# A change to a kernel

A Trainium2 kernel in raw Bass. Each change is traced through the code before it is run; then its result is given, and at the end why.

## The inputs

From the reference program:

~~~python
D_MODEL = 2048
BATCH = 1
SEQ = 256
DEPTH = 1
GRID_W = 64
CTX_LEN = 256
EPS = 1e-6
M_HEADS = 8
M_HEAD_DIM = 128
M_WIDTH = M_HEADS * M_HEAD_DIM
M_CHUNK = 128
CONV_K = 5
F_BIAS_LO = 3.0
F_BIAS_HI = 6.0
A_HEADS = 8
A_HALF_DIM = 64
A_V_DIM = 2 * A_HALF_DIM
A_WIDTH = A_HEADS * A_V_DIM
Q_BLOCK = 128
ROPE_BASE = 10000.0
P_HEADS = 8
N_KEYS = 128
N_EXPERTS = N_KEYS * N_KEYS
P_KEY_DIM = 256
P_TOPK = 16
TOKEN_BLOCK = 128
IN_SIZES = (M_WIDTH, M_WIDTH, M_WIDTH, M_WIDTH, 4 * M_HEADS, A_WIDTH, A_WIDTH, A_WIDTH, D_MODEL, D_MODEL)
P_IN = sum(IN_SIZES)
GATE_OFFSET = 4 * M_WIDTH
DEPTH_2 = 2
GLA_HEADS = 4
GLA_DK = D_MODEL // 16
GLA_DV = D_MODEL // 8
GLA_LOWRANK = 16
GLA_TAU = 16.0
GLA_CHUNK = 64
FOX_HEADS = 8
FOX_DH = D_MODEL // 16
FOX_W = FOX_HEADS * FOX_DH
FOX_BLOCK = 128
S5_WIDTH = D_MODEL
S5_GROUP_CH = 16
S5_GROUPS = S5_WIDTH // S5_GROUP_CH
S5_STATE = 64
N_EVEN = (DEPTH_2 + 1) // 2
N_ODD = DEPTH_2 // 2
AB_IN = sum(AB_SIZES)
def setup_inputs(seed=0):
    out = dict(first_inputs(seed))
    for name, value in second_inputs(seed + 1).items():
        if name != "x":
            out[name + "_2"] = value
    return out
def setup_inputs(seed=0):
    import zlib
    import numpy as np
    out = dict(_drawn_inputs(seed))
    spreads = {}
    factors = {'norm1_w': 8.0,
     'conv_b': 8.0,
     'm_norm_w': 8.0,
     'lambdas': 5.681,
     'a_norm_w': 8.0,
     'norm2_w': 8.0,
     'w_pq': 2.993,
     'expert_u': 3.36,
     'expert_v': 2.983,
     'ab_norm_g_2': 6.401,
     'gla_alpha_b_2': 37.712,
     'gla_head_g_2': 47.542,
     'fox_f_b_2': 5.645,
     'c_norm_g_2': 47.564,
     's5_lambda_re_2': 64.0,
     's5_lambda_im_2': 41.736,
     's5_log_step_2': 44.0,
     's5_b_re_2': 58.272,
     's5_b_im_2': 58.856,
     's5_c_re_2': 58.496,
     's5_c_im_2': 58.936,
     'glu_b_2': 64.0,
     'final_norm_g_2': 31.779}
    for name, (base, spread) in spreads.items():
        noise = np.random.default_rng([zlib.crc32(name.encode()), seed]).standard_normal(out[name].shape)
        drawn = base * np.exp(spread * noise) if base else spread * noise
        out[name] = jnp.asarray(drawn.astype(out[name].dtype))
    for name, factor in factors.items():
        out[name] = (out[name] * factor).astype(out[name].dtype)
    return out
~~~

## The kernel

This version passes the check below. Parts that the changes do not touch are left out, as marked.

~~~python
import itertools
import math
from contextlib import ExitStack, contextmanager
import numpy as np
import concourse.bass as bass
from concourse import mybir
F32 = mybir.dt.float32
U32 = mybir.dt.uint32
F32R = mybir.dt.float32r
ALU = mybir.AluOpType
ACT = mybir.ActivationFunctionType
AX = mybir.AxisListType
P = 128
D = 2048
KT = D // P
T = 256
IT = T // P
# ... lines 18 to 25 left out
        self.before = None
# ... lines 27 to 29 left out
        def sem(name):
            mine.append(stack.enter_context(self.nc.semaphore(name)))
            return mine[-1]
# ... lines 33 to 41 left out
        self.before = (stack, mine)
class Chain:
    def __init__(self, eng, sem):
        self.eng, self.sem, self.n, self.turn = eng, sem, 0, 0
    def __call__(self, ins):
        ins.then_inc(self.sem, 1)
        self.n += 1
        self.eng.wait_ge(self.sem, self.turn + self.n)
# ... lines 50 to 56 left out
    cut = ap[:, bass.ds(i, 1)] if len(ap.shape) == 2 else ap[:, bass.ds(i, 1), :]
# ... lines 58 to 63 left out
class Operand:
# ... lines 65 to 67 left out
    def cast(self, act, q):
        k = slice(4 * q, 4 * q + 4)
        self.nc.scalar.activation(fast(self.high[:, k, :]), self.source[:, k, :], ACT.Copy).then_inc(self.high_done, 1)
    def subtract(self, dve, q):
        k = slice(4 * q, 4 * q + 4)
# ... lines 73 to 148 left out
def stream(st, nc, name, w, segments, buffers, banks, hooks=None, small=()):
# ... lines 150 to 158 left out
    with st.stage() as (block, sem):
        unit_in = [sem(f"{name}_unit_in{s}") for s in range(slots)]
        topped, split_done, units_used = sem(f"{name}_topped"), sem(f"{name}_split_done"), sem(f"{name}_units_used")
        small_in, chain = sem(f"{name}_small_in"), sem(f"{name}_chain")
# ... lines 163 to 170 left out
        def _(sp):
            for dst, src in small:
                sp.dma_start(dst, src).then_inc(small_in, 16)
# ... lines 174 to 179 left out
        def _(pe):
            hooks.pe_start(pe)
            if small:
                pe.wait_ge(small_in, 16 * len(small))
            before = None
            for seg in segments:
# ... lines 186 to 192 left out
                if seg["kind"] == "fm":
                    def body(i, seg=seg, u0=u0, ready=ready, bank_free=bank_free):
                        for s in range(RING):
                            bank_free(pe, i, s)
                            parts = 2 if seg.get("halves") else 1
                            for k in range(KT):
# ... lines 199 to 204 left out
                                n = seg["cols"] // parts
# ... lines 206 to 251 left out
        def empty(eng, u, seg, n, link):
            eng.wait_ge(units_used, 2 * u + 2)
            if seg["kind"] == "fm":
                if seg["begun"]:
                    eng.wait_ge(seg["begun"], n + 1)
                seg["evac"](eng, n, banks[n % RING][:, 0:seg["cols"]], link).then_inc(seg["free"], 1)
# ... lines 258 to 262 left out
        def _(act):
# ... lines 264 to 275 left out
            if small:
                act.wait_ge(small_in, 16 * len(small))
# ... lines 278 to 291 left out
        def _(dve):
# ... lines 293 to 303 left out
            if small:
                dve.wait_ge(small_in, 16 * len(small))
# ... lines 306 to 316 left out
H = 8
MW = 1024
CTX = 256
def first_gates_and_modulation(st, nc, t, hT, parts, ring, banks, modc, c_silu, gate_rows, con):
    with ExitStack() as own, st.stage() as (block, sem):
# ... lines 322 to 324 left out
        rows = sb("mod_rows", [P, 2, 512])
# ... lines 326 to 337 left out
        small_in, x_in = sem("mod_small_in"), sem("mod_x_in")
# ... lines 339 to 341 left out
        silu_done, rows_done, turned = sem("mod_silu_done"), sem("mod_rows_done"), sem("mod_turned")
        mean_done, root_done, chain = sem("mod_mean_done"), sem("mod_root_done"), sem("mod_chain")
        @block.sync
        def _(sp):
            sp.dma_start(c2[:, :, :], t["c2"]).then_inc(small_in, 16)
            sp.dma_start(w1[:, :], t["norm1_w"]).then_inc(small_in, 16)
            sp.dma_start(bm[:, :], t["b_mod"][:, 0:32]).then_inc(small_in, 16)
            sp.dma_start(wg[:, :, :], t["w_gate"]).then_inc(small_in, 16)
            sp.dma_start(bg[:, :], t["b_gate"]).then_inc(small_in, 16)
# ... lines 351 to 358 left out
        def _(act):
            act.wait_ge(small_in, 80)
# ... lines 361 to 369 left out
            for g in range(2):
                nc.scalar.activation(rows[:, g, :], banks[g][:, :], ACT.Copy).then_inc(rows_done, 1)
            act.wait_ge(gain_done, 1)
            for k in range(KT):
                for s, cols in enumerate((slice(CTX, 512), slice(0, CTX))):
                    nc.scalar.activation(hT[:, k, cols], hT[:, k, cols], ACT.Identity, scale=gain[:, k, s:s + 1], bias=modc[:, k, s:s + 1]).then_inc(h_done, 1)
# ... lines 376 to 378 left out
        def _(pe):
# ... lines 380 to 390 left out
            for g in range(2):
                pe.wait_ge(rows_done, g + 1)
# ... lines 393 to 402 left out
        def _(dve):
            link = Chain(dve, chain)
            nc.vector.memset(c_wide[:, :, :], 0.0).then_inc(wide_zeroed, 1)
            dve.wait_ge(small_in, 80)
# ... lines 407 to 432 left out
class ModulationSums:
    def __init__(self, nc, t, con, groups, base, rows, acc, c_silu, modc2, first, found, product):
        self.nc, self.t, self.con, self.rows_in, self.groups, self.base = nc, t, con, con["mod_rows_in"], groups, base
        self.rows, self.acc, self.c_silu, self.found, self.product = rows, acc, c_silu, found, product
        self.count = KT * len(groups)
        self.cols = modc2[:, first * KT:(first + len(groups)) * KT]
        self.n = 0
    def bind(self, sem):
        self.summed, self.zeroed, self.row_done = sem(f"mod_summed{self.base}"), sem(f"mod_zeroed{self.base}"), sem(f"mod_row_done{self.base}")
        self.multiplied, self.picked = sem(f"mod_multiplied{self.base}"), sem(f"mod_picked{self.base}")
    def loads(self, gp):
        self.nc.gpsimd.memset(self.acc, 0.0).then_inc(self.zeroed, 1)
# ... lines 445 to 450 left out
    def add_row(self, dve):
# ... lines 452 to 454 left out
        if n == 0:
            dve.wait_ge(self.zeroed, 1)
# ... lines 457 to 474 left out
    def add_bias(self, dve):
        dve.wait_ge(self.picked, self.count // 4)
        self.nc.vector.tensor_tensor(self.cols, self.cols, self.found, ALU.add).then_inc(self.picked, 1)
    def done(self, eng):
        eng.wait_ge(self.picked, self.count // 4 + 1)
class FirstChain(Hooks):
    uses_gp = True
    AT_V = 2 * KT
    def __init__(self, nc, t, sums, brow, banks, b, cols, con):
        self.nc, self.t, self.sums, self.brow, self.banks, self.con = nc, t, sums, brow, banks, con
        self.q, self.k, self.ones_of_v, self.cols = b["q"], b["k"], b["v"][:, :, :, P:P + 1], cols
        self.given, self.rows = b["gate_rows"], b["gate_rows"][0:8, :].rearrange("p (d t) -> p d t", d=2)
# ... lines 487 to 508 left out
    def sp_step(self, sp, h):
        if h == 6:
            for dst, src in ((self.taps, "conv_w"), (self.conv_b, "conv_b"), (self.cos, "c_cos"), (self.sin, "c_sin"), (self.perm, "c_perm")):
                sp.dma_start(dst, self.t[src]).then_inc(self.rope_in, 16)
# ... lines 513 to 549 left out
    def act_step(self, act, u):
# ... lines 551 to 563 left out
        if u == KT - 1:
            act.wait_ge(self.cols_done, 1)
            nc.scalar.activation(self.cols[:, 0:96], self.banks[4][:, 0:96], ACT.Copy).then_inc(self.cols_out, 1)
# ... lines 567 to 589 left out
        nc, link, banks = self.nc, self.link, self.banks
# ... lines 591 to 621 left out
    def convolve(self, dve, lane):
# ... lines 623 to 634 left out
        for tap in (0, 1, 3, 4):
            o = tap - 2
            to, of = slice(max(0, -o), T - max(0, o)), slice(max(0, o), T - max(0, -o))
# ... lines 638 to 672 left out
def first_projection(st, nc, t, hp, buffers, banks, c_silu, acc, rows, modc2, b, cols, con):
    with ExitStack() as own:
# ... lines 675 to 690 left out
        stream(st, nc, "in", t["w_in"], [
            dict(kind="fm", n=16, cols=512, on="vector", both=lambda k: hp[:, :, k, CTX:], begin=q_begin, evac=q_out),
            dict(kind="fm", n=16, cols=512, rhs=lambda s, k: hp[:, s, k, :], evac=k_out),
            *(dict(kind="tm", n=1, tiles=4, on="vector", lhs=rows_of(0), evac=lambda dve, _, tile, psum, c=c: v_out(dve, c, tile, psum)) for c in range(4)),
            dict(kind="tm", n=2, tiles=2, on="vector", lhs=rows_of(CTX), evac=z_out),
        ], buffers, banks, FirstChain(nc, t, sums, brow, banks, b, cols, con),
            small=[(bias[:, :], t["b_in"]), (modc2[:, 0:2 * KT], t["b_mod"][:, 2 * KT:4 * KT])])
def mlstm(st, nc, t, banks, b, g, hm, con):
    with ExitStack() as own, st.stage() as (block, sem):
        def sb(name, shape):
            return own.enter_context(nc.sbuf_tensor(name, shape, F32))
        mask = sb("ml_mask", [P, 2, 2, T])
# ... lines 703 to 707 left out
        small_in, scores, bent = sem("ml_small_in"), sem("ml_scores"), sem("ml_masked_done")
        exps, weighted, values, out_done = sem("ml_exps"), sem("ml_weighted"), sem("ml_values"), sem("ml_out_done")
        chain = sem("ml_chain")
        def G(h):
# ... lines 712 to 715 left out
        def _(sp):
            sp.dma_start(mask[:, :, :, :], t["c_mmask"]).then_inc(small_in, 16)
            sp.dma_start(sel[:, :, :], t["c_sel"]).then_inc(small_in, 16)
        @block.tensor
        def _(pe):
            pe.wait_ge(small_in, 32)
            def score(h):
                if h >= 2:
                    pe.wait_ge(weighted, 4 * (h - 1))
                for j in range(4):
                    nc.tensor.matmul(S(h, j), b["k"][:, h, j * P:(j + 1) * P], b["q"][:, h, :], start=True, stop=True)
                nc.tensor.matmul(G(h)[:, :], sel[:, h, :], g["rows"][:, :, :].rearrange("p d t -> p (d t)"), start=True, stop=True).then_inc(scores, 1)
            def value(h):
                pe.wait_ge(weighted, 4 * (h + 1))
                if h >= 1:
                    pe.wait_ge(out_done, h)
                for d in range(2):
                    for i in range(IT):
                        for j in range(4):
                            mm = nc.tensor.matmul(banks[6 + d][:, i * 256:i * 256 + P + 1], decay[:, h % 2, j, d, i * P:(i + 1) * P],
                                                  b["v"][:, j, h, :], start=(j == 0), stop=(j == 3))
                mm.then_inc(values, 1)
            score(0)
            score(1)
            for h in range(H):
                if h + 2 < H:
                    score(h + 2)
                value(h)
        @block.scalar
        def _(act):
            for h in range(H):
# ... lines 747 to 749 left out
                for j in range(4):
                    for d in range(2):
                        src = G(h)[:, d * T:(d + 1) * T] if j < 2 else masked[:, h % 2, j - 2, d, :]
                        c = (4 * d + j) * 8 + h
                        nc.scalar.activation(decay[:, h % 2, j, d, :], src, ACT.Exp, bias=g["cols"][:, c:c + 1]).then_inc(exps, 1)
        @block.vector
        def _(dve):
            link = Chain(dve, chain)
            dve.wait_ge(small_in, 32)
            def bend(h):
# ... lines 760 to 762 left out
                for j in range(2):
                    nc.vector.tensor_tensor(masked[:, h % 2, j, :, :], G(h)[:, :].rearrange("p (d t) -> p d t", d=2), mask[:, j, :, :], ALU.add).then_inc(bent, 1)
# ... lines 765 to 769 left out
            def finish(h):
# ... lines 771 to 774 left out
                link(nc.vector.tensor_tensor(den[:, :], den[:, :], g["cols"][:, 64 + h:96:8], ALU.max))
# ... lines 776 to 793 left out
def differential_attention(st, nc, t, banks, b, oa, con):
    with ExitStack() as own, st.stage() as (block, sem):
# ... lines 796 to 805 left out
        small_in, scores, maxed, exps = sem("da_small_in"), sem("da_scores"), sem("da_maxed"), sem("da_exps")
        mixed, turned, turned_out, values, out_done = sem("da_mixed"), sem("da_turned"), sem("da_turned_out"), sem("da_values"), sem("da_out_done")
        lam_sum, lam_exp, chain = sem("da_lam_sum"), sem("da_lam_exp"), sem("da_chain")
        N = H * IT
        scale = 64.0 ** -0.5
        @block.sync
        def _(sp):
            sp.dma_start(lam4[:, :, :], t["lambdas"]).then_inc(small_in, 16)
        @block.tensor
        def _(pe):
            def score(n):
                h, i = divmod(n, IT)
                if n >= 2:
                    pe.wait_ge(exps, 2 * (n - 1))
                for m in range(2):
                    r = slice(64 * m, 64 * m + 64)
                    mm = nc.tensor.matmul(banks[2 * (n % 2) + m][:, :], b["q"][r, 8 + h, i * P:(i + 1) * P], b["k"][r, 8 + h, :], start=True, stop=True)
                mm.then_inc(scores, 1)
            def turn(n):
                pe.wait_ge(mixed, n + 1)
                if n >= 2:
                    pe.wait_ge(turned_out, n - 1)
                for j in range(4):
                    mm = nc.tensor.transpose(banks[4 + n % 2][:, j * P:(j + 1) * P], probs[:, n % 2, 0, j * P:(j + 1) * P], con["ident"])
                mm.then_inc(turned, 1)
            def value(n):
                h, i = divmod(n, IT)
                pe.wait_ge(turned_out, n + 1)
                if n >= 2:
                    pe.wait_ge(out_done, n - 1)
                for j in range(4):
                    mm = nc.tensor.matmul(banks[6 + n % 2][:, 0:P], pT[:, n % 2, j * P:(j + 1) * P], b["v"][:, j, 8 + h, 0:P], start=(j == 0), stop=(j == 3))
                mm.then_inc(values, 1)
            score(0)
            score(1)
            for n in range(N):
                turn(n)
                if n + 2 < N:
                    score(n + 2)
                if n >= 1:
                    value(n - 1)
            value(N - 1)
        @block.scalar
        def _(act):
            act.wait_ge(lam_sum, 2)
            nc.scalar.activation(lam2[:, :], lam2[:, :], ACT.Exp).then_inc(lam_exp, 1)
            for n in range(N + 1):
                if n < N:
# ... lines 854 to 865 left out
        def _(dve):
            link = Chain(dve, chain)
            dve.wait_ge(small_in, 16)
# ... lines 869 to 893 left out
            for n in range(N):
                if n + 1 < N:
# ... lines 896 to 899 left out
            keep(N - 2)
            keep(N - 1)
# ... lines 902 to 909 left out
def mixer_heads_out(st, nc, t, banks, hm, z, oa, yT, con):
    with ExitStack() as own, st.stage() as (block, sem):
# ... lines 912 to 917 left out
        small_in, squared, mean_done, root_done = sem("mo_small_in"), sem("mo_squared"), sem("mo_mean_done"), sem("mo_root_done")
        sig_done, d_done, m_done, chain, gchain = sem("mo_sig_done"), sem("mo_d_done"), sem("mo_m_done"), sem("mo_chain"), sem("mo_gchain")
        turned, emptied, inv_done = sem("mo_turned"), sem("mo_emptied"), sem("mo_inv_done")
        src = (hm, oa)
        @block.sync
        def _(sp):
            sp.dma_start(wm[:, :], t["m_norm_w"]).then_inc(small_in, 16)
            sp.dma_start(wa[:, :], t["a_norm_w"]).then_inc(small_in, 16)
# ... lines 926 to 936 left out
        def _(dve):
# ... lines 938 to 945 left out
            dve.wait_ge(small_in, 32)
# ... lines 947 to 953 left out
        def _(gp):
            link = Chain(gp, gchain)
            gp.wait_ge(small_in, 32)
# ... lines 957 to 970 left out
class RowNorm:
    def __init__(self, nc, name, bank, src, dst, gain, con, root, squares, gain_of=None, shift=None):
        self.nc, self.name, self.bank, self.src, self.dst, self.gain = nc, name, bank, src, dst, gain
# ... lines 974 to 990 left out
    def dve_scale(self, dve, q):
        for k in range(4 * q, 4 * q + 4):
            self.nc.vector.scalar_tensor_tensor(out=self.dst[:, k, :], in0=self.src[:, k, :], scalar=self.gain[:, k:k + 1], in1=self.root,
                                                op0=ALU.mult, op1=ALU.mult).then_inc(self.scaled, 1)
    def act_shift(self, act, q):
        act.wait_ge(self.scaled, 4 * q + 4)
        if self.shift is not None:
            for k in range(4 * q, 4 * q + 4):
                self.nc.scalar.activation(self.dst[:, k, :], self.dst[:, k, :], ACT.Identity, bias=self.shift[:, k:k + 1]).then_inc(self.shifted, 1)
            act.wait_ge(self.shifted, 4 * q + 4)
class TwofoldNorm(RowNorm):
    def __init__(self, nc, name, banks, src, dst, first_gain, gain, con, roots, weighed):
        super().__init__(nc, name, banks[0], src, dst, gain, con, roots[:, 0, :], dst[:, 0, :])
# ... lines 1004 to 1013 left out
    def act_squares(self, act):
        self.nc.scalar.activation(self.dst[:, 0:4, :], self.src[:, 0:4, :], ACT.Square).then_inc(self.squared, 1)
# ... lines 1016 to 1020 left out
    def dve_root(self, dve):
        nc, link, x2 = self.nc, Chain(dve, self.chain), self.dst
# ... lines 1023 to 1048 left out
        self.nc, self.name, self.src, self.total, self.squares = nc, name, src, total, squares
# ... lines 1050 to 1163 left out
class QueryChain(SplitFirst):
# ... lines 1165 to 1168 left out
    def bind(self, sem, segments):
# ... lines 1170 to 1173 left out
        segments[1]["lead"] = self.score
# ... lines 1175 to 1178 left out
    def score(self, pe):
        pe.wait_ge(self.keys_in, 32)
        pe.wait_ge(self.q_free, RING + 2)
        for tile in range(IT):
            for f in range(2):
                mm = self.nc.tensor.matmul(self.bank[:, (2 * tile + f) * P:(2 * tile + f + 1) * P], self.q[:, f, tile * P:(tile + 1) * P], self.keys[:, f, :],
                                           start=True, stop=True)
        mm.then_inc(self.scored, 1)
# ... lines 1187 to 1201 left out
def peer_experts(st, nc, t, banks, h2, q, keys, vb, h2tm, selection, idxs, gates, con, xT, g2):
    SLOTS = 8
    N = E8 * IT
# ... lines 1205 to 1214 left out
    with st.stage() as (block, sem):
        u_used, v_used, staged_done, passed = sem("pe_u_used"), sem("pe_v_used"), sem("pe_staged_done"), sem("pe_passed")
        gelu_done, weights_done, diag_done, zeroed = sem("pe_gelu_done"), sem("pe_weights_done"), sem("pe_diag_done"), sem("pe_zeroed")
# ... lines 1218 to 1221 left out
        LAST = (N - 1) * TOPK
        by_pe, by_dve = (0, 2, 4, 6, 8, 10, 12, 15), (1, 3, 5, 7, 9, 11, 13, 14)
        ytm = h2tm
        def last_row(eng, e):
            if e < SLOTS:
                eng.wait_ge(v_in[e], (N - 1) * 32 + 16)
                return vb[:, e, :]
            eng.wait_ge(u_in[e - SLOTS], N * 32 + 16)
            return ub[:, e - SLOTS, :]
        @block.gpsimd
        def _(gp):
# ... lines 1233 to 1269 left out
            step(N - 1, E8 - 1, 0, 0, u=False)
        @block.vector
        def _(dve):
# ... lines 1273 to 1285 left out
            for tile in range(IT):
                dve.wait_ge(h_out, 4 * tile + 4)
                step(tile, 0, tile)
                if tile == 0:
                    dve.wait_ge(scores_out, E8 - 1)
                    for b in range(8):
                        nc.vector.memset(banks[b][:, :], 0.0).then_inc(zeroed, 1)
# ... lines 1293 to 1297 left out
            for tile in range(IT):
                step(N - 2 + tile, E8 - 1, tile)
            dve.wait_ge(weights_done, N)
            dve.wait_ge(u_used, N * TOPK)
# ... lines 1302 to 1319 left out
            for b in range(4):
                part = slice(b * 512, (b + 1) * 512)
# ... lines 1322 to 1326 left out
        def _(act):
# ... lines 1328 to 1353 left out
            gelu(N - 2, 0)
            diagonals(N - 2, 0)
            gelu(N - 1, 1)
            act.wait_ge(weights_done, N)
# ... lines 1358 to 1364 left out
        def _(pe):
# ... lines 1366 to 1376 left out
            pe.wait_ge(zeroed, 8)
# ... lines 1378 to 1389 left out
            step(N - 2, E8 - 1, 0)
            def turn(tile, parts, done):
                for b in parts:
                    pe.wait_ge(done, b + 1)
                    for f in range(4 * b, 4 * b + 4):
                        mm = nc.tensor.transpose(banks[4 * tile + b][:, (f % 4) * P:(f % 4 + 1) * P], ytm[:, tile, f * P:(f + 1) * P], con["ident"])
                    mm.then_inc(turned, 1)
            for k, e in enumerate(by_pe):
# ... lines 1398 to 1403 left out
                if e in (6, 8):
                    turn(0, (0, 1) if e == 6 else (2, 3), copied)
            turn(1, range(4), joined)
    own.close()
G = 4
SUB = 16
NB = T // SUB
# ... lines 1411 to 1414 left out
        self.nc, self.h, self.banks, self.small, self.la, self.fr = nc, source, banks, small, la, fr
# ... lines 1416 to 1476 left out
            self.link(nc.vector.tensor_single_scalar(fx[:, 0, :], fx[:, 0, :], 0.0, ALU.min))
            self.link(nc.vector.tensor_tensor(fx[:, 0, :], fx[:, 0, :], fx[:, 1, :], ALU.subtract))
            self.link(nc.vector.tensor_tensor_scan(fr[:, 0, :], ones[0:8, :], fx[:, 0, :], 0.0, ALU.mult, ALU.add))
            self.link(nc.vector.tensor_single_scalar(fr[:, 1, :], fr[:, 0, :], -1.0, ALU.mult))
def gla_and_fox(st, nc, t, banks, qk, v, la, o, fr, of, con):
    with ExitStack() as own, st.stage() as (block, sem):
        def sb(name, shape):
            return own.enter_context(nc.sbuf_tensor(name, shape, F32))
        place = sb("ga_place", [P, SUB, P])
        diag_mask = sb("ga_diag_mask", [P, P])
        dq = sb("ga_dq", [P, G, T])
        qd = sb("ga_qd", [P, G, T])
        kd = sb("ga_kd", [P, 3, G, T])
        pair = sb("ga_pair", [P, 3, G * NB, SUB])
        at = sb("ga_at", [P, 2, G, T])
        small_in, dq_in, dq_out, q_done = sem("ga_small_in"), sem("ga_dq_in"), sem("ga_dq_out"), sem("ga_q_done")
        kexp, kdone, kused = sem("ga_kexp"), sem("ga_kdone"), sem("ga_kused")
        diff, pexp, pdone, pused = sem("ga_diff"), sem("ga_pexp"), sem("ga_pdone"), sem("ga_pused")
        chain, gchain, at_done, values, inner = sem("ga_chain"), sem("ga_gchain"), sem("ga_at_done"), sem("ga_values"), sem("ga_inner")
        zeroed = sem("ga_zeroed")
        q, k = qk[:, 0:4, :], qk[:, 4:8, :]
        mask = sb("fx_mask", [P, IT, T])
        pairs = sb("fx_pair", [40, 8, T])
        rows = sb("fx_rows", [40, T])
        minus = sb("fx_minus", [40, T])
        s = sb("fx_scores", [P, 2, T])
        mx = sb("fx_max", [P, 2, 2])
        sums = sb("fx_sums", [P, 2])
# ... lines 1505 to 1510 stand in the diff
        score_of = lambda n: banks[6][:, 0:wide(n)]
        turn_of = lambda n: banks[7][:, 0:wide(n)]
# ... lines 1513 to 1522 stand in the diff
                act.wait_ge(diff, j + 1)
                nc.scalar.activation(pair[:, j % 3, :, j:SUB], pair[:, j % 3, :, j:SUB], ACT.Exp).then_inc(pexp, 1)
            def exponential(n):
                act.wait_ge(maxed, n + 1)
                nc.scalar.activation(s[:, n % 2, 0:wide(n)], s[:, n % 2, 0:wide(n)], ACT.Exp, bias=mx[:, n % 2, 1:2], accum_out=sums[:, n % 2:n % 2 + 1]).then_inc(exps, 1)
            def put_turned(n):
                act.wait_ge(turned, n + 1)
                if n >= 2:
                    act.wait_ge(fx_values, n - 1)
                nc.scalar.activation(pT[:, n % 2, 0:wide(n)], turn_of(n), ACT.Copy).then_inc(turned_out, 1)
            act.wait_ge(dq_in, 2)
            nc.scalar.activation(dq[:, :, :], dq[:, :, :], ACT.Exp).then_inc(dq_out, 1)
            pair_exponential(0)
            for m in range(1, NB):
                j = m - 1
                exponential(j)
                pair_exponential(j + 1)
                if m >= 4:
                    act.wait_ge(kused, m - 3)
                for h in range(G):
                    ins = nc.scalar.activation(kd[:, m % 3, h, 0:SUB * m], la[:, h, 0:SUB * m], ACT.Exp, scale=-1.0, bias=la[:, h, SUB * m - 1:SUB * m])
                    ins.then_inc(kexp, 1)
                put_turned(j)
            exponential(N - 1)
            put_turned(N - 1)
        @block.gpsimd
        def _(gp):
            gp_la = la[:, :, :].rearrange("p g (m s) -> p g m s", s=SUB)
            d4 = dq[:, :, :].rearrange("p g (m s) -> p g m s", s=SUB)
            nc.gpsimd.tensor_copy(d4[:, :, 0, :], gp_la[:, :, 0, :]).then_inc(dq_in, 1)
            for h in range(G):
                ins = nc.gpsimd.tensor_tensor(d4[:, h, 1:, :], gp_la[:, h, 1:, :], gp_la[:, h, 0:NB - 1, SUB - 1:SUB].broadcast_to([P, NB - 1, SUB]), ALU.subtract)
                ins.then_inc(gchain, 1)
            gp.wait_ge(gchain, G)
            gp.sem_inc(dq_in, 1)
            gp.wait_ge(dq_out, 1)
            nc.gpsimd.tensor_tensor(qd[:, :, :], q, dq[:, :, :], ALU.mult).then_inc(q_done, 1)
            for m in range(1, NB):
                gp.wait_ge(kexp, G * m)
                nc.gpsimd.tensor_tensor(kd[:, m % 3, :, 0:SUB * m], kd[:, m % 3, :, 0:SUB * m], k[:, :, 0:SUB * m], ALU.mult).then_inc(kdone, 1)
        @block.vector
        def _(dve):
            link = Chain(dve, chain)
            flat = lambda a: a.rearrange("p g (m s) -> p (g m) s", s=SUB)
            b3, q3, k3 = flat(la[:, :, :]), flat(q), flat(k)
            def difference(j):
                if j >= 3:
                    dve.wait_ge(pused, j - 2)
                n = SUB - j
                nc.vector.tensor_tensor(pair[:, j % 3, :, j:SUB], b3[:, :, j:SUB], b3[:, :, j:j + 1].broadcast_to([P, G * NB, n]), ALU.subtract).then_inc(diff, 1)
            def products(j):
                n = SUB - j
                dve.wait_ge(pexp, j + 1)
                link(nc.vector.tensor_tensor(pair[:, j % 3, :, j:SUB], pair[:, j % 3, :, j:SUB], q3[:, :, j:SUB], ALU.mult))
                nc.vector.tensor_tensor(pair[:, j % 3, :, j:SUB], pair[:, j % 3, :, j:SUB], k3[:, :, j:j + 1].broadcast_to([P, G * NB, n]), ALU.mult).then_inc(pdone, 1)
            fx_link = Chain(dve, fx_chain)
            def maxima(n):
                i, w = n % IT, wide(n)
                dve.wait_ge(scores, n + 1)
                if n >= 2:
                    dve.wait_ge(turned, n - 1)
                fx_link(nc.vector.scalar_tensor_tensor(out=s[:, n % 2, 0:w], in0=score_of(n), scalar=scale, in1=mask[:, i, 0:w], op0=ALU.mult, op1=ALU.add))
                fx_link(nc.vector.reduce_max(mx[:, n % 2, 0:1], s[:, n % 2, 0:w], axis=AX.X))
                nc.vector.tensor_single_scalar(mx[:, n % 2, 1:2], mx[:, n % 2, 0:1], -1.0, ALU.mult).then_inc(maxed, 1)
            def normalise(n):
                w = wide(n)
                dve.wait_ge(exps, n + 1)
                fx_link(nc.vector.reciprocal(sums[:, n % 2:n % 2 + 1], sums[:, n % 2:n % 2 + 1]))
                nc.vector.tensor_scalar(s[:, n % 2, 0:w], s[:, n % 2, 0:w], sums[:, n % 2:n % 2 + 1], None, ALU.mult).then_inc(normed, 1)
            def keep(n):
# ... lines 1593 to 1618 stand in the diff
                    heads = banks[g2][:, :].rearrange("p (g t) -> p g t", g=2)
                    own_half = slice(jt * P, (jt + 1) * P)
                    link(nc.vector.tensor_tensor(at[:, jt, 2 * g2:2 * g2 + 2, own_half], heads[:, :, own_half],
                                                 diag_mask[:, :].unsqueeze(1).broadcast_to([P, 2, P]), ALU.mult))
            dve.wait_ge(kused, NB - 1)
            for jt in range(2):
                for g2 in range(2):
                    between = banks[2 + 2 * jt + g2][:, :].rearrange("p (g t) -> p g t", g=2)
                    own_half = slice(jt * P, (jt + 1) * P)
                    dst = at[:, jt, 2 * g2:2 * g2 + 2, own_half]
                    link(nc.vector.tensor_tensor(dst, dst, between[:, :, own_half], ALU.add))
                    if jt == 0:
                        link(nc.vector.tensor_copy(at[:, 0, 2 * g2:2 * g2 + 2, P:T], between[:, :, P:T]))
            dve.sem_inc(at_done, 1)
            for i in range(IT):
                for g2 in range(2):
                    dve.wait_ge(values, 2 * i + g2 + 1)
                    link(nc.vector.tensor_single_scalar(o[:, i, 2 * g2:2 * g2 + 2, :], banks[g2][:, :].rearrange("p (g d) -> p g d", g=2), float(P) ** -0.5, ALU.mult))
                dve.sem_inc(inner, 1)
        @block.tensor
        def _(pe):
            def score(n):
                h, i = divmod(n, IT)
                w = wide(n)
                if n >= 1:
                    pe.wait_ge(maxed, n)
                nc.tensor.matmul(score_of(n), qk[:, 8 + h, i * P:(i + 1) * P], qk[:, 16 + h, 0:w], start=True, stop=False, skip_group_check=True)
                nc.tensor.matmul(score_of(n), rows[:, i * P:(i + 1) * P], pairs[:, h, 0:w], start=False, stop=True, skip_group_check=True).then_inc(scores, 1)
            def turn(n):
                pe.wait_ge(normed, n + 1)
                if n >= 1:
                    pe.wait_ge(out_done, n)
                for j in range(n % IT + 1):
                    mm = nc.tensor.transpose(turn_of(n)[:, j * P:(j + 1) * P], s[:, n % 2, j * P:(j + 1) * P], con["ident"])
                mm.then_inc(turned, 1)
            def value(n):
                h, i = divmod(n, IT)
                pe.wait_ge(turned_out, n + 1)
# ... lines 1657 to 1689 stand in the diff
                if i:
                    pe.wait_ge(inner, i)
                for h in range(G):
                    out = banks[h // 2][:, (h % 2) * 256:(h % 2 + 1) * 256]
                    for jt in range(i + 1):
                        mm = nc.tensor.matmul(out, at[:, jt, h, i * P:(i + 1) * P], v[:, jt, h * 256:(h + 1) * 256], start=(jt == 0), stop=(jt == i))
                    if h % 2:
                        mm.then_inc(values, 1)
def ab_heads_out(st, nc, t, banks, og, of, gates, mixed, con):
    with ExitStack() as own, st.stage() as (block, sem):
        def sb(name, shape):
            return own.enter_context(nc.sbuf_tensor(name, shape, F32))
        wg = sb("ao_w", [P, 1024])
        sq = sb("ao_sq", [P, IT * G, 256])
        ms = sb("ao_ms", [P, IT * G])
        small_in, squared, mean_done, root_done = sem("ao_small_in"), sem("ao_squared"), sem("ao_mean_done"), sem("ao_root_done")
        g_done, f_done, chain, turned, emptied = sem("ao_g_done"), sem("ao_f_done"), sem("ao_chain"), sem("ao_turned"), sem("ao_emptied")
        o3 = og[:, :, :, :].rearrange("p i g d -> p (i g) d")
        rows = og[:, :, :, :].rearrange("p i g d -> p i (g d)")
        frows = of[:, :, :, :].rearrange("p i h d -> p i (h d)")
        @block.sync
        def _(sp):
            sp.dma_start(wg[:, :], t["head_g"]).then_inc(small_in, 16)
        @block.scalar
        def _(act):
            nc.scalar.activation(sq[:, :, :], o3, ACT.Square).then_inc(squared, 1)
            act.wait_ge(mean_done, 1)
            nc.scalar.activation(ms[:, :], ms[:, :], ACT.Sqrt).then_inc(root_done, 1)
# ... lines 1718 to 1724 left out
        def _(dve):
# ... lines 1726 to 1731 left out
            link(nc.vector.tensor_tensor(o3, o3, ms[:, :].unsqueeze(2).broadcast_to([P, IT * G, 256]), ALU.mult))
            dve.wait_ge(small_in, 16)
# ... lines 1734 to 1749 left out
def layer_ab(st, nc, t, banks, con, xT, tables):
    with ExitStack() as own:
# ... lines 1752 to 1759 left out
        la = sb("ab_log_sums", [P, G, T], heads)
        fr = sb("ab_forget_rows", [8, 2, T], heads)
        with ExitStack() as s2:
# ... lines 1763 to 1765 left out
            stream(st, nc, "ab", t["w_ab"], [
                dict(kind="fm", n=4, cols=512, on="vector", both=lambda k: both[:, :, k, :], **ends(nc, qk)),
                dict(kind="fm", n=20, cols=512, on="vector", both=lambda k: both[:, :, k, :], **ends(nc, qk[:, 4:24, :])),
# ... lines 1769 to 1774 left out
        og = sb("ab_og", [P, IT, G, 256], heads)
# ... lines 1776 to 1781 left out
        stream(st, nc, "ab_out", t["w_ab_out"], [dict(kind="fm", n=16, cols=512, on="vector", both=lambda k: both_out[:, :, k, :], evac=add_to(nc, xT))],
               stream_buffers(sb, "ab_out", own), banks,
               SplitAndStep(nc, t, "ab_out", h3, *out, tables, sb, RunningSquares(nc, "n4", xT, con["row_total"], sb("n4_squares", [P, 4, T]))))
PAIRS = 64
STEP = 4
NQ = 4
QP = PAIRS // NQ
# ... lines 1789 to 1794 left out
class SplitAndStep(SplitFirst):
# ... lines 1796 to 1807 left out
    def bind(self, sem, segments):
        super().bind(sem, segments)
        self.row_squares.bind(sem, segments[0]["free"])
        self.small_in, self.chain, self.step_done, self.arg_done = sem("sp_small_in"), sem("sp_chain"), sem("sp_step"), sem("sp_arg")
        self.mag_done, self.trig_done, self.inverse, self.gp_chain = sem("sp_mag"), sem("sp_trig"), sem("sp_inverse"), sem("sp_gp_chain")
    def sp_step(self, sp, h):
        if h == 3:
            for dst, src in ((self.lr, "s5_lr"), (self.li, "s5_li"), (self.ls, "s5_ls")):
                sp.dma_start(dst[:, :], self.t[src]).then_inc(self.small_in, 16)
    def act_step(self, act, u):
        self.row_squares.act_step(act, u)
        nc = self.nc
        if u == 1:
            act.wait_ge(self.small_in, 48)
# ... lines 1822 to 1832 left out
    def dve_step(self, dve, u):
# ... lines 1834 to 1836 left out
        if u == 1:
            dve.wait_ge(self.small_in, 48)
# ... lines 1839 to 1856 left out
    def gp(self, gp):
# ... lines 1858 to 1870 left out
        def swing(out, value):
            link(nc.gpsimd.tensor_single_scalar(out[:, 0], value[:, 1], -1.0, ALU.mult))
            link(nc.gpsimd.tensor_copy(out[:, 1], value[:, 1]))
# ... lines 1874 to 1922 left out
class S5Rows:
    C = 16
    def __init__(self, nc, sb, tables, spare):
# ... lines 1926 to 1930 left out
        self.own_group = [(slice(64 * k, 64 * k + 64), slice(self.C * k, self.C * k + self.C)) for k in range(2)]
    def product(self, eng, link, q, steps, table, rows, out, op):
        C = self.C
        p1, p2 = self.b1[:, :, 0:steps, :], self.b2[:, :, 0:steps, :]
        for n0 in range(0, QP, QP // 2):
            here, pairs = slice(n0, n0 + QP // 2), slice(q * QP + n0, q * QP + n0 + QP // 2)
            for p, (k, n) in zip((p1, p2), rows):
                row = self.raw[q % 2][:, here, k, :].unsqueeze(2).broadcast_to([P, QP // 2, steps, C])
                by = table[:, n, :, pairs].rearrange("p s q -> p q s").unsqueeze(3).broadcast_to([P, QP // 2, steps, C])
                link(eng.tensor_tensor(p, row, by, ALU.mult))
            for part, cols in self.own_group:
                link(eng.tensor_tensor(out[part, here, :, cols], p1[part], p2[part], op))
# ... lines 1943 to 1950 left out
def s5_blocks(st, nc, t, banks, u, us, tables, rows, con):
    with ExitStack() as own, st.stage() as (block, sem):
# ... lines 1953 to 1958 left out
        rows.h[1], rows.raw[1] = sb("read_1", [P, QP, 2, STEP + 1, 32]), sb("raw_1", [P, QP, 4, rows.C])
# ... lines 1960 to 1967 left out
        d_in, zeroed, chain, kept_done = sem("ss_d_in"), sem("ss_zeroed"), sem("ss_chain"), sem("ss_kept")
# ... lines 1969 to 1973 left out
        def pairs(q):
            return slice(q * QP, (q + 1) * QP)
# ... lines 1976 to 1978 left out
        def _(sp):
            sp.dma_start(rows.raw[1][:, :, :, :], t["s5_bc"][:, pairs(1), :, :]).then_inc(raw_in[1], 16)
# ... lines 1981 to 1983 left out
            sp.dma_start(rows.raw[0][:, :, :, :], t["s5_bc"][:, pairs(2), :, :]).then_inc(raw_in[0], 16)
# ... lines 1985 to 1987 left out
            sp.dma_start(rows.raw[1][:, :, :, :], t["s5_bc"][:, pairs(3), :, :]).then_inc(raw_in[1], 16)
# ... lines 1989 to 1992 left out
        def _(pe):
            def turn(q):
                if q >= 1:
                    pe.wait_ge(gt_done, q)
                for n in range(8):
                    if 8 * q + n >= 2:
                        pe.wait_ge(g_out, 8 * q + n - 1)
                    for j in range(4):
                        mm = nc.tensor.transpose(banks[n % 2][:, j * P:(j + 1) * P], gt[:, 2 * n + j // 2, j % 2, :, :].rearrange("p s c -> p (s c)"), con["ident"])
                    mm.then_inc(turned, 1)
# ... lines 2003 to 2038 left out
            turn(0)
            states(0, range(4))
            kernels(0)
            for q in range(NQ):
                if q + 1 < NQ:
                    turn(q + 1)
# ... lines 2045 to 2049 left out
        def _(act):
            def take_own(q):
# ... lines 2052 to 2054 left out
                else:
                    act.wait_ge(zeroed, 2)
                for part, cols in rows.own_group:
                    nc.scalar.activation(now[part, :, :, cols], rows.raw[q % 2][part, :, 0:2, :], ACT.Copy).then_inc(own_done, 1)
# ... lines 2059 to 2064 left out
            def take_x(q):
                if q >= 1:
                    act.wait_ge(scanned, q)
                else:
                    act.wait_ge(zeroed, 3)
                nc.scalar.activation(kept[:, :, 1:], decay[:, pairs(q)].unsqueeze(2).broadcast_to([P, QP, GROUPS - 1]), ACT.Copy).then_inc(kept_done, 1)
# ... lines 2071 to 2074 left out
            def take_m(q):
                act.wait_ge(zeroed, 2)
# ... lines 2077 to 2101 left out
        def _(dve):
            link = Chain(dve, chain)
            nc.vector.memset(now[:, :, :, :], 0.0).then_inc(zeroed, 1)
            nc.vector.memset(m[:, :, :], 0.0).then_inc(zeroed, 1)
            link(nc.vector.memset(x[:, :, :, 0:1], 0.0))
            nc.vector.memset(kept[:, :, 0:1], 0.0).then_inc(zeroed, 1)
# ... lines 2108 to 2113 left out
            def prepare(q):
                near = [turns[:, k, 0, pairs(q), :].unsqueeze(2).broadcast_to([P, QP, COLS, ROWS]) for k in range(2)]
                far = [turns[:, k, 1, pairs(q), :].unsqueeze(3).broadcast_to([P, QP, COLS, ROWS]) for k in range(2)]
# ... lines 2117 to 2121 left out
            def scan(q):
# ... lines 2123 to 2132 left out
                late, early = slice(1, GROUPS), slice(0, GROUPS - 1)
# ... lines 2134 to 2180 left out
        self.nc, self.t, self.rows, self.u, self.stacked = nc, t, rows, ug, stacked
# ... lines 2182 to 2248 left out
def layer_c(st, nc, t, banks, con, xT, tables):
    with ExitStack() as own:
# ... lines 2251 to 2258 left out
        with ExitStack() as s1:
# ... lines 2260 to 2262 left out
            stream(st, nc, "c_in", t["w_c_in"], [
                dict(kind="fm", n=32, cols=512, on="vector", both=lambda k: both[:, :, k, :], **ends(nc, ug))], stream_buffers(sb, "c", s1, slots=3), banks,
# ... lines 2265 to 2272 left out
        stream(st, nc, "glu", t["w_glu_out"], [
            dict(kind="fm", n=16, cols=512, on="vector", both=lambda k: both[:, :, k, :], begin=sig_begin, evac=sig_in),
            dict(kind="fm", n=16, cols=512, on="vector", both=lambda k: both_out[:, :, k, :], evac=add_to(nc, xT))], buffers, banks,
            GluChain(nc, ug, parts, sig, out, RunningSquares(nc, "nf2", xT, con["row_total"], sb("nf2_squares", [P, 4, T]))), small=[(gb[:, :], t["glu_b"])])
def layout_second(i):
# ... lines 2278 to 2293 left out
    pairs = lambda a: a.reshape(PAIRS, P).T
    o["s5_lr"] = pairs(i["s5_lambda_re_2"][0])
    o["s5_li"] = pairs(i["s5_lambda_im_2"][0])
    o["s5_ls"] = pairs(np.broadcast_to(i["s5_log_step_2"][0][:, None], (2 * PAIRS, 64)))
# ... lines 2298 to 2302 left out
    place = np.zeros((P, SUB, P), f)
    for j in range(SUB):
        place[:, j, r % SUB == j] = 1.0
    o["c_place"] = place
    o["c_eye"] = (r[:, None] % 32 == r[None]).astype(f)
    o["c_diag_mask"] = ((r[:, None] // SUB == r[None] // SUB) & (r[None] % SUB >= r[:, None] % SUB)).astype(f)
    q = np.arange(T).reshape(IT, P).T
    o["c_causal"] = np.where(np.arange(T)[None, None] <= q[:, :, None], 0.0, NEG).astype(f)
# ... lines 2311 to 2318 left out
    o["c_sel_pair"], o["c_row_pair"] = pair, ones_below
# ... lines 2320 to 2333 left out
def halves_of(nc, dst, bias=None):
    def begin(f, psum):
        if bias is None:
            return nc.scalar.activation(dst[:, f, :], psum, ACT.Copy)
        return nc.scalar.activation(dst[:, f, :], psum, ACT.Identity, bias=bias[:, f:f + 1])
    def evac(dve, f, psum, link):
        return nc.vector.tensor_tensor(dst[:, f, :], psum[:, 0:T], dst[:, f, :], ALU.add)
    return begin, evac
def ends(nc, dst):
    begin, evac = halves_of(nc, dst)
# ... lines 2344 to 2348 left out
        self.nc, self.t, self.yT, self.y_parts, self.sums, self.banks, self.xT = nc, t, yT, y, sums, banks, xT
# ... lines 2350 to 2404 left out
def first_mixer(st, nc, t, banks, con, xT, modc2, c_silu, row_total):
    with ExitStack() as own:
# ... lines 2407 to 2420 left out
        g = {"rows": gate_rows[0:8, :].rearrange("p (d t) -> p d t", d=2), "cols": sb("gate_cols", [P, 96], att)[:, :]}
        yT = k_cols[:, 0:8, :].rearrange("p a (b t) -> p (a b) t", b=2)
        with ExitStack() as s1:
# ... lines 2424 to 2427 left out
            first_projection(st, nc, t, hp, buffers, banks, c_silu, acc, rows, modc2, b, g["cols"], con)
# ... lines 2429 to 2434 left out
        with ExitStack() as s2:
# ... lines 2436 to 2450 left out
            stream(st, nc, "mix", t["w_mix"], [
                dict(kind="fm", n=32, cols=512, on="vector", both=lambda k: hp[:, :, k, CTX:], begin=gate_begin, evac=gate_out),
                dict(kind="fm", n=16, cols=512, halves=True, on="vector", rhs=lambda s, k: y[s][:, k, :], evac=chain.merge,
                     lead=lambda pe: sums.sum_partitions(pe, banks)),
                dict(kind="fm", n=16, cols=512, on="vector", both=lambda k: hp[:, :, k, CTX:], evac=mix_out)],
                buffers, banks, chain, small=[(gb[:, :], t["b_in_gates"]), (modc2[:, 2 * KT:4 * KT], t["b_mod"][:, 4 * KT:6 * KT])])
def peer_block(st, nc, t, banks, con, xT, modc2, row_total):
    with ExitStack() as own:
# ... lines 2459 to 2468 left out
        with ExitStack() as s2:
# ... lines 2470 to 2473 left out
            stream(st, nc, "pq", t["w_pq"], [
                dict(kind="fm", n=4, cols=512, on="vector", both=lambda k: both[:, :, k, :], **ends(nc, qT)),
                dict(kind="fm", n=12, cols=512, on="vector", both=lambda k: both[:, :, k, :], **ends(nc, qT[:, 4:16, :]))],
# ... lines 2477 to 2480 left out
        banks = [ctx.enter_context(nc.psum_tensor(f"bank{i}", [P, 512], F32)) for i in range(8)]
# ... lines 2482 to 2580 left out
~~~

## The check

Each version is built for the chip and then run in the instruction-level simulator with its race detector on. The run must end, and the outputs must be finite and agree with the reference within bounds. A version can fail by a data race, a semaphore race, a deadlock, NaN or inf, wrong values, a read of memory that it has not written, or a refusal by the build. The simulator fills memory that was never written with NaN and refuses most reads of bytes that still belong to an earlier tile. The race detector takes semaphore waits and drains, with what follows from them, as order. Queue order serves between TensorE's matmuls and transposes, except in the row-tile case below; on another engine it does not order a compute instruction's write after an earlier compute instruction's read, whatever the distance. It also counts as data races, when nothing orders them, two engines on one PSUM bank and 32-partition quadrant, reads included; two matmuls from different row tiles of one tiling mode into one bank and quadrant; and two Pool instructions in which different Q7 cores both read or both write the same 16 partitions, the cores being counted from each operand's start partition. A wait on an engine's compute instruction covers its earlier compute instructions. Most reads of SBUF or PSUM bytes last written under another tensor's name are refused, padding included.

## Change 1, to the kernel above

~~~diff
--- before.py
+++ after.py
@@ -1505,6 +1505,7 @@
         pT = sb("fx_pt", [P, 2, T])
         fx_in, scores, maxed, exps, normed = sem("fx_small_in"), sem("fx_scores_done"), sem("fx_maxed"), sem("fx_exps"), sem("fx_normed")
         turned, turned_out, fx_values, out_done, rows_done, fx_chain = sem("fx_turned"), sem("fx_turned_out"), sem("fx_values"), sem("fx_out_done"), sem("fx_rows_done"), sem("fx_chain")
+        place_in, mask_in = sem("ga_place_in"), sem("fx_mask_in")
         scale = float(P) ** -0.5
         N = H * IT
         wide = lambda n: (n % IT + 1) * P
@@ -1513,10 +1514,11 @@
         value_of = lambda n: banks[7][:, T:T + P]
         @block.sync
         def _(sp):
-            for dst, src in ((place[:, :, :], "c_place"), (diag_mask[:, :], "c_diag_mask")):
-                sp.dma_start(dst, t[src]).then_inc(small_in, 16)
-            for dst, src in ((pairs[:, :, :], "c_sel_pair"), (rows[:, :], "c_row_pair"), (mask[:, :, :], "c_causal")):
+            sp.dma_start(place[:, :, :], t["c_place"]).then_inc(place_in, 16)
+            for dst, src in ((pairs[:, :, :], "c_sel_pair"), (rows[:, :], "c_row_pair")):
                 sp.dma_start(dst, t[src]).then_inc(fx_in, 16)
+            sp.dma_start(mask[:, :, :], t["c_causal"]).then_inc(mask_in, 16)
+            sp.dma_start(diag_mask[:, :], t["c_diag_mask"]).then_inc(small_in, 16)
         @block.scalar
         def _(act):
             def pair_exponential(j):
@@ -1593,26 +1595,28 @@
                 h, i = divmod(n, IT)
                 dve.wait_ge(fx_values, n + 1)
                 nc.vector.tensor_copy(of[:, i, h, :], value_of(n)).then_inc(out_done, 1)
+            difference(0)
             for n in range(4):
                 nc.vector.memset(banks[2 + n][:, :], 0.0).then_inc(zeroed, 1)
-            difference(0)
+            products(0)
             difference(1)
-            dve.wait_ge(fx_in, 48)
+            dve.wait_ge(fx_in, 32)
             nc.vector.tensor_single_scalar(rows[0:8, :], fr[:, 0, :], 1.0 / scale, ALU.mult).then_inc(rows_done, 1)
             fx_link(nc.vector.tensor_single_scalar(minus[32:40, :], fr[:, 1, :], 1.0 / scale, ALU.mult))
             nc.vector.tensor_tensor(pairs[32:40, :, :], pairs[32:40, :, :], minus[32:40, :].unsqueeze(1).broadcast_to([8, 8, T]), ALU.mult).then_inc(rows_done, 1)
+            dve.wait_ge(mask_in, 16)
             maxima(0)
             for j in range(SUB):
                 if j >= 1:
                     keep(j - 1)
-                products(j)
+                    products(j)
                 normalise(j)
                 if j + 1 < N:
                     maxima(j + 1)
                 if j + 2 < SUB:
                     difference(j + 2)
             keep(N - 1)
-            dve.wait_ge(small_in, 32)
+            dve.wait_ge(small_in, 16)
             dve.wait_ge(pused, SUB)
             for jt in range(2):
                 for g2 in range(2):
@@ -1657,33 +1661,41 @@
                 for j in range(i + 1):
                     mm = nc.tensor.matmul(value_of(n), pT[:, n % 2, j * P:(j + 1) * P], v[:, j, 1024 + h * P:1024 + (h + 1) * P], start=(j == 0), stop=(j == i), skip_group_check=True)
                 mm.then_inc(fx_values, 1)
-            pe.wait_ge(fx_in, 48)
-            pe.wait_ge(rows_done, 2)
-            score(0)
-            pe.wait_ge(small_in, 32)
-            pe.wait_ge(q_done, 1)
-            pe.wait_ge(zeroed, 4)
-            for j in range(SUB):
-                if j + 1 < N:
-                    score(j + 1)
+            def blocks(m):
+                pe.wait_ge(kdone, m)
+                for h in range(G):
+                    cols = slice((h % 2) * T + SUB * m, (h % 2) * T + SUB * (m + 1))
+                    n = min(P, SUB * m)
+                    mm = nc.tensor.matmul(banks[2 + h // 2][0:n, cols], kd[:, m % 3, h, 0:n], qd[:, h, SUB * m:SUB * (m + 1)], start=True, stop=True)
+                    if SUB * m > P:
+                        n = SUB * m - P
+                        mm = nc.tensor.matmul(banks[4 + h // 2][0:n, cols], kd[:, m % 3, h, P:P + n], qd[:, h, SUB * m:SUB * (m + 1)], start=True, stop=True)
+                mm.then_inc(kused, 1)
+            def placing(j):
                 pe.wait_ge(pdone, j + 1)
                 for g2 in range(2):
                     out = banks[g2][:, :].rearrange("p (m s) -> p m s", s=SUB)[:, :, j:SUB]
                     mm = nc.tensor.matmul(out, place[:, j, :], pair[:, j % 3, g2 * 2 * NB:(g2 + 1) * 2 * NB, j:SUB], start=(j == 0), stop=(j == SUB - 1),
                                           skip_group_check=True)
                 mm.then_inc(pused, 1)
+            pe.wait_ge(place_in, 16)
+            placing(0)
+            pe.wait_ge(q_done, 1)
+            pe.wait_ge(zeroed, 4)
+            blocks(1)
+            pe.wait_ge(fx_in, 32)
+            pe.wait_ge(rows_done, 2)
+            score(0)
+            score(1)
+            turn(0)
+            value(0)
+            for j in range(1, SUB):
+                if j + 1 < N:
+                    score(j + 1)
+                placing(j)
                 turn(j)
-                m = j + 1
-                if m < NB:
-                    pe.wait_ge(kdone, m)
-                    for h in range(G):
-                        cols = slice((h % 2) * T + SUB * m, (h % 2) * T + SUB * (m + 1))
-                        n = min(P, SUB * m)
-                        mm = nc.tensor.matmul(banks[2 + h // 2][0:n, cols], kd[:, m % 3, h, 0:n], qd[:, h, SUB * m:SUB * (m + 1)], start=True, stop=True)
-                        if SUB * m > P:
-                            n = SUB * m - P
-                            mm = nc.tensor.matmul(banks[4 + h // 2][0:n, cols], kd[:, m % 3, h, P:P + n], qd[:, h, SUB * m:SUB * (m + 1)], start=True, stop=True)
-                    mm.then_inc(kused, 1)
+                if j + 1 < NB:
+                    blocks(j + 1)
                 value(j)
             pe.wait_ge(at_done, 1)
             for i in range(IT):
~~~

### Trace

1. The diff, hunk by hunk.
   - Hunk 1 adds two semaphores, `place_in` and `mask_in`.
   - Hunk 2 gives the `place` load to `place_in` and the `mask` load to `mask_in`. `fx_in` keeps two loads (`pairs`, `rows`), and `small_in` keeps one (`diag_mask`).
   - Hunk 3 (VectorE) moves `difference(0)` before the four memsets of banks 2 to 5 and moves `products(0)` up to just after them. The `fx_in` wait becomes 32, a `mask_in` wait of 16 comes before `maxima(0)`, `products(j)` runs only for j >= 1, and the late `small_in` wait becomes 16.
   - Hunk 4 (TensorE) splits the loop body into `placing(j)` (banks 0 and 1) and `blocks(m)` (banks 2 to 5). The order becomes `placing(0)`, `blocks(1)`, `score(0)`, `score(1)`, `turn(0)`, `value(0)`, then a loop for j from 1 to 15.

2. DMA counts. `place_in` reaches 16 from one load, and `pe.wait_ge(place_in, 16)` takes it all. `fx_in` reaches 32 from two loads, and both waits ask for 32. `mask_in` reaches 16 and VectorE waits for 16. `small_in` reaches 16 with the single `diag_mask` load. The Trainium skill's DMA page says that only the full 16 per transfer means all the data has landed, and every wait asks for the full sum. These counts agree.

3. Who reads each loaded tile, and behind which wait?
   - `place` is read by `placing`, after `place_in`.
   - `mask` is read by `maxima`, after `mask_in`.
   - `rows` and `pairs` are rewritten on VectorE after `fx_in` 32 and read by `score` after `fx_in` 32 and `rows_done` 2.
   - `diag_mask` is read after `small_in` 16.
   No read is left uncovered.

4. VectorE opening, by hand. `difference(0)` writes slot 0 of `pair` and raises `diff` to 1. The memsets raise `zeroed` to 4. `products(0)` does `dve.wait_ge(pexp, j + 1)`, that is `pexp` >= 1. ScalarE supplies it from `pair_exponential(0)`, which follows `act.wait_ge(dq_in, 2)` and the `dq` exponential. Pool raises `dq_in` to 2 from a `tensor_copy` and `sem_inc` with no VectorE dependence. So `products(0)` finishes: `pdone` = 1. Could the earlier placing make VectorE wait on something behind it? No: `pexp` 1 depends only on `diff` 1 and `dq_in` 2. Then `difference(1)` gives `diff` = 2 in slot 1, and `rows_done` reaches 2 after the loads.

5. VectorE next issues `maxima(0)`. Its first wait is `dve.wait_ge(scores, n + 1)`, so it needs `scores` >= 1. The only increment of `scores` is at the end of `score(n)` on TensorE.

6. TensorE opening, by hand. `placing(0)` waits `pdone` >= 1, which step 4 supplies. It writes banks 0 and 1 with `start=True`, and `pused` becomes 1. `q_done` >= 1 comes from Pool's `qd` product after `dq_out` 1, which ScalarE raises without TensorE. `zeroed` >= 4 is met. Then comes `blocks(1)`: `pe.wait_ge(kdone, m)` with m = 1. Only after it stand `pe.wait_ge(fx_in, 32)`, `pe.wait_ge(rows_done, 2)` and `score(0)`. So can `kdone` reach 1 before any score has been issued?

7. `kdone` is raised by Pool after `gp.wait_ge(kexp, G * m)`, which for m = 1 is `kexp` >= 4. ScalarE raises `kexp` once per head inside `for m in range(1, NB)`. The first trip, m = 1 and j = 0, issues in this order: `exponential(0)`, `pair_exponential(1)`, the four `kd` activations, `put_turned(0)`. `exponential(0)` begins with `act.wait_ge(maxed, n + 1)`, so `maxed` >= 1. The four `kd` activations stand behind that wait in ScalarE's stream. The Trainium skill's PSUM page calls the ScalarE queue strict FIFO, so they cannot overtake it.

8. `maxed` is raised only by the last instruction of `maxima(n)` on VectorE. For n = 0 that is behind `scores` >= 1 (step 5). The chain is therefore:
   - TensorE in `blocks(1)` waits for `kdone` 1 from Pool.
   - Pool waits for `kexp` 4 from ScalarE.
   - ScalarE in `exponential(0)` waits for `maxed` 1 from VectorE.
   - VectorE in `maxima(0)` waits for `scores` 1 from TensorE.
   - TensorE's `score(0)` is behind `blocks(1)`.
   The circle closes over four engines.

9. Is there another way out? The diff touches neither the ScalarE loop nor the Pool loop; both are printed in full between hunks 2 and 3. No other instruction increments `scores`, `maxed`, `kexp` or `kdone`. TensorE's reordering, as the skill's TensorE page states it, only pulls weight loads ahead, while matmuls stay in program order, and an engine's own wait is not passed by later matmuls. In the old order, `score(0)` and `score(1)` preceded the first `kdone` wait, and `maxed` 1 thus came free of `kdone`. The change reverses exactly that pair.

10. Values at the stop: `pdone` 1, `pused` 1, `diff` 2, `zeroed` 4, `rows_done` 2, `q_done` 1, `pexp` 1, `kexp` 0, `kdone` 0, `scores` 0, `maxed` 0. None of these depends on timing.

11. Could a race be reported before the stop? Slot 0 of `pair` goes VectorE, ScalarE, VectorE, TensorE through `diff`, `pexp`, `link` and `pdone`. Slot 1 is separate. Banks 2 to 5 are written only by the memsets by then, while `placing(0)` uses banks 0 and 1. The `rows` rewrite follows its load. No unordered pair shows up in this prefix.

12. The later trips, had they been reached, for completeness. At j = 1 `score(2)` needs `maxed` 2, `placing(1)` needs `pdone` 2, `turn(1)` needs `normed` 2 and `out_done` 1, and `blocks(2)` needs `kdone` 2. At j = 15, `score` and `blocks` are skipped. `pdone` and `pused` still reach 16 and `kused` reaches 15. The totals match the waits, so the counts are not at fault; the cycle of step 8 is in the opening.

13. Weighing. The load split, the semaphore counts and the slots hold. The cycle in step 8 is met on every schedule, in the first trip, before any score is issued. The forecast is a deadlock among TensorE, Pool, ScalarE and VectorE.

Verdict before the run: it deadlocks (chance of passing: 2 in 100).

### Result

The version deadlocked.

~~~text
DeadlockException: Deadlock detected!
simulate(): machine quiescent with 57 timeline(s) still parked — deadlock:
  core 0 I-12933: parked on SemWait { wait: SyncWait { sync_type: semaphore, id: 210, ant_name: Some("fx_maxed"), wait_mode: sem_ge_imm, wait_value: Some(1), wait_reg: None }, receive_overhead_ns: 8 }
  core 0 I-13124: parked on SemWait { wait: SyncWait { sync_type: semaphore, id: 181, ant_name: Some("ga_kexp"), wait_mode: sem_ge_imm, wait_value: Some(4), wait_reg: None }, receive_overhead_ns: 35 }
[cut]
~~~

## Trying a fix

Step 8 found this fault. "fx_maxed" wait value 1 is ScalarE's `exponential(0)`; "ga_kexp" wait value 4 is Pool's `G * m` for m = 1. The other waits are cut. `blocks(1)` must follow `score(0)`; after `turn(0)` it matches the loop's order.

~~~diff
--- before.py
+++ after.py
@@ -1683,5 +1683,4 @@
             pe.wait_ge(q_done, 1)
             pe.wait_ge(zeroed, 4)
-            blocks(1)
             pe.wait_ge(fx_in, 32)
             pe.wait_ge(rows_done, 2)
@@ -1689,4 +1688,5 @@
             score(1)
             turn(0)
+            blocks(1)
             value(0)
             for j in range(1, SUB):
~~~

`score(0)` now frees `maxima(0)` and `exponential(0)`, so `kexp` reaches 4 and `kdone` reaches 1 before `value(0)`. `turn(0)` needs only `normed` 1, which no block product feeds. The loop keeps the old order of score, placing, turn, blocks and value. No count changes, since `kused` still ends at 15 and `pused` at 16. The remaining risk is a race in later trips that the stop hid; hand tracing of the slots and banks shows none. Chance of passing: 93 in 100.

The patched version passed the check.

The run confirms that the opening and the later trips pass with `blocks(1)` behind `turn(0)`, though not on a chip. The patch cures the fault and keeps `placing(0)` early; it gives up only `blocks(1)` ahead of the scores. "`blocks(1)` must follow `score(0)`" holds only while ScalarE issues `exponential(0)` ahead of the `kd` activations for m = 1, which read `la`. Issuing these first is another place to mend. The load split was not tested alone.

## Why change 1 failed

The deciding rule comes from the code's waits, with each engine meeting its own in program order. In the kernel before the change, `score(0)` and `score(1)` preceded the first `kdone` wait, so the softmax work on ScalarE could pass without it.

On a chip. It would hang too: the hang page of the Trainium skill names an unsatisfiable set of semaphore waits as a cause. Not run on a chip.

The trace in hindsight. The forecast was right. Step 8 decided it, from the TensorE order in step 6 and the ScalarE order in step 7. The message bears out two of its four links and agrees with step 10's `maxed` 0 and `kexp` 0. The counts hold in the patched version: `place_in` 16, `fx_in` 32, `mask_in` 16, `small_in` 16, and `kused` ending at 15 with `pused` at 16. The step 11 doubt about an earlier race is settled: the reported failure is the deadlock, and the patched version passes with the race detector on. Step 12's later trips were not reached in the failing version; in the patched version they ran and passed. No verdict rested on left-out lines.

To carry over. When work on one engine is moved ahead of work that fed another chain, follow its first wait through every engine's program order, and check that no producer's stream holds an earlier wait that needs the work now placed behind.
